# A change to a kernel

A Trainium2 kernel in Tile for eight cores. Each change is traced through the code before it is run; then its result is given, and at the end why.

## The inputs

From the reference program:

~~~python
D_MODEL = 1024
BATCH = 1
SEQ = 2048
DEPTH = 1
EXPAND = 2
D_MIX = EXPAND * D_MODEL
W_CONF = D_MIX // 2
W_HYENA = D_MIX - W_CONF
N_GROUPS_CONF = 8
N_GROUPS_HYENA = 8
CONF_KERNEL = 31
HYENA_ORDER = 2
HYENA_SHORT_KERNEL = 3
FILTER_EMB_DIM = 33
FILTER_ORDER = 64
FILTER_SIN_W = 1.0
DECAY_TARGET = 1e-2
FAST_DECAY_PCT = 0.3
SLOW_DECAY_PCT = 1.5
NORM_EPS = 1e-5
D_IN_PROJ = 3 * W_CONF + (HYENA_ORDER + 1) * W_HYENA + W_HYENA
SPLIT_IDX = [W_CONF, 2 * W_CONF, 3 * W_CONF, 3 * W_CONF + (HYENA_ORDER + 1) * W_HYENA]
kernel_name = "hybrid_conformer_hyena_block"
_first_inputs = setup_float32
_narrow_inputs = setup_float32
~~~

The reference program's inputs, by name, type and shape, before any split over the cores:

~~~text
x: bfloat16 [1, 2048, 1024]
norm_g: bfloat16 [1, 1024]
w_in: bfloat16 [1, 1024, 7168]
conf_dw_w: bfloat16 [1, 31, 1024]
conf_dw_b: bfloat16 [1, 1024]
conf_ln_g: bfloat16 [1, 1024]
conf_ln_b: bfloat16 [1, 1024]
hy_short_w: bfloat16 [1, 3, 3072]
hy_short_b: bfloat16 [1, 3072]
filt_w1: bfloat16 [1, 33, 64]
filt_b1: bfloat16 [1, 64]
filt_freq1: bfloat16 [1, 64]
filt_w2: bfloat16 [1, 64, 64]
filt_b2: bfloat16 [1, 64]
filt_freq2: bfloat16 [1, 64]
filt_w3: bfloat16 [1, 64, 64]
filt_b3: bfloat16 [1, 64]
filt_freq3: bfloat16 [1, 64]
filt_w_out: bfloat16 [1, 64, 2048]
hy_deltas: bfloat16 [1, 2, 1024]
hy_skip: bfloat16 [1, 1024]
hy_norm_g: bfloat16 [1, 1024]
w_out: bfloat16 [1, 2048, 1024]
final_g: bfloat16 [1024]
~~~

## The kernel

This version passes the check below. Lines that stand in the diff are not repeated here, as marked.

~~~python
import numpy as np
# ... lines 2 to 7 stand in the diff
AF = mybir.ActivationFunctionType
NPBF = ml_dtypes.bfloat16
EPS = 1e-5
WIN = 98
NWIN = 21
GROUPS = [list(range(8))]
def input_shard_spec():
    return {}
def _consts():
    b = np.arange(128)
    k1 = np.arange(128)
    th = 2 * np.pi * np.outer(b, k1) / 128
    th16 = 2 * np.pi * np.outer(b, 16 + 32 * k1) / 4096
    C, S, C16, S16 = np.cos(th), np.sin(th), np.cos(th16), np.sin(th16)
    dft = np.stack([C, S, -S, C16, -S16, C16.T, -S16.T], axis=1)
    F1 = np.zeros((128, 16, 2, 128))
    Fi = np.zeros((128, 16, 2, 128))
    a = np.arange(16)
    for g in range(16):
        for bl in range(8):
            for j in range(16):
                ph = 2 * np.pi * ((8 * g + bl) * j / 4096 + a * j / 32)
                F1[bl * 16 + a, g, 0, bl * 16 + j] = np.cos(ph)
                Fi[bl * 16 + j, g, 0, bl * 16 + a] = np.cos(ph) * (1 if j == 0 else 2) / 4096
                if j == 0:
                    F1[bl * 16 + a, g, 1, bl * 16] = (-1.0) ** a
                    Fi[bl * 16, g, 1, bl * 16 + a] = (-1.0) ** a / 4096
                else:
                    F1[bl * 16 + a, g, 1, bl * 16 + j] = -np.sin(ph)
                    Fi[bl * 16 + j, g, 1, bl * 16 + a] = -2 * np.sin(ph) / 4096
    n = np.arange(128)
    kre, kim = np.arange(65), np.arange(1, 64)
    D1 = np.concatenate([np.cos(2 * np.pi * np.outer(n, kre) / 128), -np.sin(2 * np.pi * np.outer(n, kim) / 128)], 1)
    D2 = np.concatenate([-np.sin(2 * np.pi * np.outer(n, kre) / 128), np.cos(2 * np.pi * np.outer(n, kim) / 128)], 1)
    D2[:, 0] = 0
    D2[:, 64] = 0
    ere = np.where((kre == 0) | (kre == 64), 1.0, 2.0)
    i = np.arange(WIN)
    DI = np.concatenate([ere[:, None] * np.cos(2 * np.pi * np.outer(kre, i) / 128), -2 * np.sin(2 * np.pi * np.outer(kim, i) / 128)], 0) * (0.5 / 128)
    jt = np.arange(31)
    GA = np.concatenate([np.cos(2 * np.pi * np.outer(jt, kre) / 128), np.cos(2 * np.pi * np.outer(jt, kim) / 128)], 1)
    GB = np.concatenate([-np.sin(2 * np.pi * np.outer(jt, kre) / 128), np.sin(2 * np.pi * np.outer(jt, kim) / 128)], 1)
    L = 2048
    q = np.arange(128)
    order = np.concatenate([128 * (q % 16) + 8 * g + q // 16 for g in range(16)])
    t = np.linspace(0.0, 1.0, L).astype(np.float32)
    w = (2.0 * np.pi / L) * np.arange(L)
    f = np.linspace(1e-4, 15, 16)
    z = np.concatenate([t[:, None], np.cos(w[:, None] * f), -np.sin(w[:, None] * f)], 1)
    zT = z[order].T.astype(np.float32)
    tn = -t[order].astype(np.float64)
    parts, rest = [], tn
    for _ in range(3):
        p = rest.astype(NPBF)
        parts.append(p)
        rest = rest - p.astype(np.float64)
    tn3 = np.stack(parts)
    eye = np.eye(128)
    center = eye - 1 / 128
    ones = np.full((128, 128), 1 / 128)
    cst = np.concatenate([dft.reshape(128, -1), D1, D2, DI, eye, center, ones], 1)
    return dict(
        F1=F1.reshape(128, -1).astype(NPBF), Fi=Fi.reshape(128, -1).astype(NPBF), cst=cst.astype(NPBF),
        GAB=np.concatenate([GA, GB], 1).astype(NPBF), zT=zT, tn3=tn3.astype(NPBF),
    )
def kernel(tc, ins, outs):
    nc = tc.nc
    out = outs[0]
    cn = {k: nc.inline_tensor(np.ascontiguousarray(v), name="cn_" + k) for k, v in _consts().items()}
    pid = nc.partition_id()
    def ch(n=128):
        return bass.ds(pid * n, n)
    with (
        tc.sbuf_pool(name="cp", bufs=1) as cp,
        tc.sbuf_pool(name="wk", bufs=2) as wk,
        tc.psum_pool(name="pm", bufs=4) as pm,
        tc.psum_pool(name="pf", bufs=4) as pf,
        tc.tile_pool(name="dr", bufs=1, space=bass.MemoryType.DRAM) as dr,
    ):
        def mmt(name="mm"):
            return pm.tile([128, 512], F32, name="mm", tag="mm")
        def fft_t():
            return pf.tile([128, 512], F32, name="ft", tag="ft")
        P0, P1 = "natural_log_exp_and_others", "silu_and_others"
        ph_state = dict(pre=None, ins=[])
        def after(x, y, sync=False):
            cls = mybir.DependencyClass.Sync if sync else mybir.DependencyClass.NoSync
            tc.add_manual_dep(x.ins, y.ins.name, mybir.DependencyInfo(cls, mybir.DependencyReason.DATA), reason="order")
        def act_phase(name):
            p = nc.scalar.preload_act_table_set(name)
            for i in ph_state["ins"]:
                after(p, i)
            if ph_state["pre"] is not None:
                after(p, ph_state["pre"])
            ph_state["pre"], ph_state["ins"] = p, []
        def act(*args, **kw):
            i = nc.scalar.activation(*args, **kw)
            after(i, ph_state["pre"])
            ph_state["ins"].append(i)
            return i
        act_phase(P0)
# ... lines 109 to 114 stand in the diff
        dft = cst[:, 0:896].rearrange("p (m k) -> p m k", m=7)
# ... lines 116 to 123 stand in the diff
        nc.scalar.dma_start(out=adl_b[:], in_=ins["hy_deltas"][:, :, ch()].broadcast_to([3, 2, 128]))
        epst = cp.tile([128, 1], F32, name="epst")
        nc.vector.memset(epst[:], EPS)
        zf = cp.tile([33, 256], F32, name="zf")
        nc.sync.dma_start(out=zf[:], in_=cn["zT"][:, bass.ds(pid * 256, 256)])
        fw_b = cp.tile([64, 192], BF, name="fw_b")
        nc.gpsimd.memset(fw_b[:, 0:64], 0.0)
        fp_b = cp.tile([64, 6], BF, name="fp_b")
        wall = cp.tile([128, 7, 8, 128], BF, name="wall")
        names = ["val", "gate", "cz", "x0", "x1", "v", "hz"]
        def load_w(nm):
            s = names.index(nm)
            return nc.sync.dma_start(
                out=wall[:, s],
                in_=ins["w_in"][0, :, bass.ds(pid * 128 + 1024 * s, 128)].rearrange("(k p) c -> p k c", p=128),
            )
        nc.sync.dma_start(out=fw_b[0:33, 0:64], in_=ins["filt_w1"][0])
        nc.sync.dma_start(out=fp_b[:, 0:1], in_=ins["filt_b1"][0].unsqueeze(1))
        nc.sync.dma_start(out=fp_b[:, 3:4], in_=ins["filt_freq1"][0].unsqueeze(1))
        load_w("v")
        load_w("x1")
        for l in (1, 2):
# ... lines 146 to 158 stand in the diff
                nc.vector.scalar_tensor_tensor(u[:], x_t[i][:, sl], ss[i][:], ngb[:, sl], AL.mult, AL.mult)
                pt = pf.tile([128, 512], BF, name="ftb", tag="ft")
                for k in range(4):
# ... lines 162 to 168 stand in the diff
            for e in range(2):
                g = 2 * gg + e
                nc.tensor.matmul(pe[:, 256 * e:256 * e + 256], lhsT=tn3[:, 128 * g:128 * g + 128], rhs=adl[:], start=True, stop=True)
            act(dc[:, gg], pe[:], AF.Exp)
        act_phase(P1)
        MAG = 1.5 * 2.0 ** 23
# ... lines 175 to 181 stand in the diff
            nc.vector.tensor_scalar(fpl[:, 1:2], fp_b[:, 3 + l:4 + l], 1.0 / (2 * np.pi), None, AL.mult)
            ps = fft_t()
            kk = 33 if l == 0 else 64
            nc.tensor.matmul(ps[:64, :256], lhsT=fw[:kk, :], rhs=prev[:], start=True, stop=True)
            u = wk.tile([64, 256], F32, name="mu", tag="xb")
            nc.vector.tensor_scalar(u[:], ps[:64, :256], fpl[:, 0:1], fpl[:, 1:2], AL.add, AL.mult)
            km = wk.tile([64, 256], F32, name="mk", tag="sq")
            nc.vector.tensor_scalar(km[:], u[:], MAG, None, AL.add)
            r = wk.tile([64, 256], F32, name="mr", tag="rs")
            nc.vector.scalar_tensor_tensor(r[:], km[:], MAG, u[:], AL.subtract, AL.subtract)
            nxt = h3 if l == 2 else wk.tile([64, 256], F32, name="mh", tag="sa")
            act(nxt[:], r[:], AF.Sin, scale=-6.283185)
            prev = nxt
        h3a = cp.tile([64, 8, 256], BF, name="h3a", tag="mixc")
        ua = [[cp.tile([128, 8, 4, 128], BF, name=f"ua{i}{kh}") for kh in range(2)] for i in range(2)]
        trig = {}
        with tc.collective(replica_groups=GROUPS, shared_outs=[h3a[:]] + [ua[i][kh][:] for i in range(2) for kh in range(2)], sems=5) as cc:
            incs = []
            for i in range(2):
                for kh in range(2):
                    incs.append(cc.remote_dma_broadcast_einops(ua[i][kh][:], uT[i][kh][:], remote_sem=cc.sems[2 * i + kh], repeat="R p k t -> S p R k t"))
                    trig[i, kh] = cc.last_trigger
            ih = cc.remote_dma_broadcast_einops(h3a[:], h3[:], remote_sem=cc.sems[4], repeat="R p a -> S p R a")
            for i in range(2):
                for kh in range(2):
                    cc.wait_inc(cc.sems[2 * i + kh], incs[2 * i + kh], acquire=[ua[i][kh][:]])
            cc.wait_inc(cc.sems[4], ih, acquire=[h3a[:]])
        def gated(dma, t):
            after(dma, t, sync=True)
# ... lines 211 to 221 stand in the diff
        gated(nc.sync.dma_start(out=F1[:], in_=cn["F1"][:, :].rearrange("p (g r m) -> p g r m", g=16, r=2)), trig[1, 0])
        for nm in ["val", "gate"]:
            gated(load_w(nm), trig[1, 0])
        gated(nc.sync.dma_start(out=cst[:, :NC1], in_=cn["cst"][:, :NC1]), trig[1, 0])
        cw = cp.tile([31, 128], BF, name="cw")
        gated(nc.sync.dma_start(out=cw[:], in_=ins["conf_dw_w"][0, :, ch()]), trig[1, 1])
        gab = cp.tile([31, 256], BF, name="gab")
# ... lines 229 to 234 stand in the diff
            return pr[:, 3 * j + s:3 * j + s + 1]
        def proj_k(ps, s, i, hh, ks):
            for k in ks:
                nc.tensor.matmul(
                    ps[:], lhsT=wall[:, s, k, :],
                    rhs=ua[i][k // 4][:, 4 * hh:4 * hh + 4, k % 4, :], start=(k == 0), stop=(k == 7),
                )
        def proj_ct(s, i, hh):
            ps = mmt()
            proj_k(ps, s, i, hh, range(8))
            return ps
        class Short:
            def __init__(self, nm, s3, tg):
                self.s, self.s3 = names.index(nm), s3
                self.p = cp.tile([128, 2050], BF, name="p_" + nm, tag="p_" + tg)
                self.h = cp.tile([128, 2048], BF, name="h_" + nm, tag="h_" + tg)
                nc.gpsimd.memset(self.p[:, 0:1], 0.0)
                nc.gpsimd.memset(self.p[:, 2049:2050], 0.0)
            def evac(self, c, ps):
                nc.scalar.activation(self.p[:, 1 + 512 * c:513 + 512 * c], ps[:], AF.Copy)
                nc.scalar.activation(self.h[:, 512 * c:512 * c + 512], ps[:], AF.Identity, scale=sw(1, self.s3), bias=pr[:, 9 + self.s3:10 + self.s3])
            def conv(self, half):
                sl = slice(0, 1023) if half == 0 else slice(1023, 2048)
                p, h = self.p, self.h
                nc.vector.scalar_tensor_tensor(h[:, sl], p[:, sl], sw(0, self.s3), h[:, sl], AL.mult, AL.add)
                nc.vector.scalar_tensor_tensor(h[:, sl], p[:, sl.start + 2:sl.stop + 2], sw(2, self.s3), h[:, sl], AL.mult, AL.add)
        sv, sx1 = Short("v", 2, "v"), Short("x1", 1, "x1")
        for i in range(2):
            tiles = [(q, c, mmt()) for q in (sv, sx1) for c in range(2)]
            for kh in range(2):
                for q, c, ps in tiles:
                    proj_k(ps, q.s, i, c, range(4 * kh, 4 * kh + 4))
            for q, c, ps in tiles:
                q.evac(2 * i + c, ps)
            for q in (sv, sx1):
                q.conv(i)
        z = cp.tile([128, 2048], BF, name="z")
        zo = z[:].rearrange("p (n a) -> p a n", a=16)
# ... lines 273 to 278 stand in the diff
            for e in range(2):
                g = 2 * gg + e
                nc.tensor.matmul(ph[:, 256 * e:256 * e + 256], lhsT=h3a[:, g // 2, 128 * (g % 2):128 * (g % 2) + 128],
                                 rhs=wfo[:].rearrange("f s c -> f (s c)"), start=True, stop=True)
# ... lines 283 to 309 stand in the diff
        def spec_re(ps, A, j0, off, w):
            sl = slice(off, off + w)
            lo = 1 if j0 == 0 else 0
            nc.tensor.matmul(ps[:], lhsT=C, rhs=A[:, 0, j0:j0 + 4, sl], start=True, stop=False)
            nc.tensor.matmul(ps[:, lo * 128:], lhsT=S, rhs=A[:, 1, j0 + lo:j0 + 4, sl], start=False, stop=True)
        def spec_im(ps, A, j0, off, w):
            sl = slice(off, off + w)
# ... lines 317 to 334 stand in the diff
            pt = pf.tile([128, 1024], BF, name="ftb", tag="ft")
# ... lines 336 to 342 stand in the diff
            for gg in range(4):
                ps = fft_t()
                for e in range(4):
                    g = 4 * gg + e
                    nc.tensor.matmul(ps[:, 128 * e:128 * e + 128], lhsT=F1[:, g, r, :], rhs=zT[:, g, :], start=True, stop=True)
# ... lines 348 to 353 stand in the diff
        def prod(sl):
            tt = nc.vector.tensor_tensor
            T1, T2 = T12[:, 0, :sl.stop - sl.start], T12[:, 1, :sl.stop - sl.start]
            tt(Yr[:, sl], Xr[:, sl], Kr[:, sl], AL.mult)
            tt(T1, Xi[:, sl], Ki[:, sl], AL.mult)
            tt(Yr[:, sl], Yr[:, sl], T1, AL.subtract)
            tt(Yi[:, sl], Xr[:, sl], Ki[:, sl], AL.mult)
            tt(T2, Xi[:, sl], Kr[:, sl], AL.mult)
            tt(Yi[:, sl], Yi[:, sl], T2, AL.add)
        for j0 in range(0, 16, 4):
            if j0 == 8:
                ps = fft_t()
                nc.tensor.matmul(ps[:, 0:128], lhsT=C16, rhs=A3[:, 1, 0, :], start=True, stop=True)
                nc.tensor.matmul(ps[:, 128:256], lhsT=nS16, rhs=A3[:, 1, 0, :], start=True, stop=True)
                evac(Xr[:, 16, :], ps[:, 0:128])
                evac(Xi[:, 16, :], ps[:, 128:256])
            ps = fft_t()
            spec_re(ps, A3, j0, 0, 128)
            evac(Xr[:, j0:j0 + 4, :].rearrange("p j c -> p (j c)"), ps[:])
            ps = fft_t()
            spec_im(ps, A3, j0, 0, 128)
            evac(Xi[:, j0:j0 + 4, :].rearrange("p j c -> p (j c)"), ps[:])
            if j0 == 4:
                prod(slice(0, 8))
        prod(slice(8, 17))
        B3 = cp.tile([128, 2, 16, 128], BF, name="B3", tag="A3")
        B2 = cp.tile([128, 2, 16, 128], BF, name="B2", tag="sd")
        bD = dr.tile([2, 16, 128, 128], BF, name="bD")
        for j0 in range(0, 16, 4):
            sl = slice(j0, j0 + 4)
            lo = 1 if j0 == 0 else 0
            ps = fft_t()
            nc.tensor.matmul(ps[:], lhsT=C, rhs=Yr[:, sl], start=True, stop=False)
            nc.tensor.matmul(ps[:], lhsT=nS, rhs=Yi[:, sl], start=False, stop=True)
            evac(B3[:, 0, sl].rearrange("p j c -> p (j c)"), ps[:])
            ps = fft_t()
            if lo:
                nc.tensor.matmul(ps[:, 0:128], lhsT=C16T, rhs=Yr[:, 16], start=True, stop=False)
                nc.tensor.matmul(ps[:, 0:128], lhsT=nS16T, rhs=Yi[:, 16], start=False, stop=True)
            sl1 = slice(j0 + lo, j0 + 4)
            nc.tensor.matmul(ps[:, 128 * lo:], lhsT=S, rhs=Yr[:, sl1], start=True, stop=False)
            nc.tensor.matmul(ps[:, 128 * lo:], lhsT=C, rhs=Yi[:, sl1], start=False, stop=True)
            evac(B3[:, 1, sl].rearrange("p j c -> p (j c)"), ps[:])
# ... lines 397 to 435 stand in the diff
        for w0 in range(0, NWIN, 4):
            n = min(4, NWIN - w0)
            for (D, Y, kx) in ((D1, YP, 0), (D2, YQ, 1)):
                ps = fft_t()
                nc.tensor.matmul(ps[:, :128 * n], lhsT=D, rhs=aw[:, w0:w0 + n, :], start=True, stop=True)
# ... lines 441 to 448 stand in the diff
        for w0 in range(0, NWIN, 5):
            n = min(5, NWIN - w0)
            t0 = WIN * w0
            T = min(WIN * n, 2048 - t0)
            chunks.append((t0, T))
            ps = fft_t()
            for e in range(n):
                W = min(WIN, T - WIN * e)
                nc.tensor.matmul(ps[:, WIN * e:WIN * e + W], lhsT=YP[:, w0 + e, :], rhs=DI[:, :W], start=True, stop=False)
                nc.tensor.matmul(ps[:, WIN * e:WIN * e + W], lhsT=YQ[:, w0 + e, :], rhs=DI[:, :W], start=False, stop=True)
            xb = wk.tile([128, 490], BF, name="xb")
            nc.scalar.activation(xb[:, :T], ps[:, :T], AF.Identity, bias=pr[:, 12:13])
            pc = fft_t()
            nc.tensor.matmul(pc[:, :T], lhsT=center, rhs=xb[:, :T], start=True, stop=True)
            sq = wk.tile([128, 490], BF, name="sq")
            nc.scalar.activation(sq[:, :T], pc[:, :T], AF.Square)
            pv = fft_t()
            nc.tensor.matmul(pv[:, :T], lhsT=ones, rhs=sq[:, :T], start=True, stop=True)
            ln = wk.tile([128, 490], F32, name="ln")
            act(ln[:, :T], pv[:, :T], AF.Ln, bias=epst[:])
# ... lines 469 to 500 stand in the diff
        yxv = yx[:].rearrange("p (a g b) -> p g b a", a=16, g=16)
        x0v = hx0[:].rearrange("p (a g b) -> p g b a", a=16, g=16)
        for g in range(16):
            if g % 4 == 0:
                ps = fft_t()
            e = g % 4
            for r in range(2):
                nc.tensor.matmul(ps[:, 128 * e:128 * e + 128], lhsT=B2[:, r, g, :], rhs=Fi[:, g, r, :], start=(r == 0), stop=(r == 1))
            nc.vector.tensor_tensor(yxv[:, g], ps[:, 128 * e:128 * e + 128].rearrange("p (b a) -> p b a", b=8), x0v[:, g], AL.mult)
        for c in range(4):
            sl = slice(512 * c, 512 * c + 512)
            sq = wk.tile([128, 512], BF, name="sqh", tag="sq")
            nc.scalar.activation(sq[:], yx[:, sl], AF.Square)
            pv = fft_t()
            nc.tensor.matmul(pv[:], lhsT=ones, rhs=sq[:], start=True, stop=True)
            ln = wk.tile([128, 512], F32, name="lnh", tag="ln")
            act(ln[:], pv[:], AF.Ln, bias=epst[:])
            rs = wk.tile([128, 512], BF, name="rsh", tag="rs")
            act(rs[:], ln[:], AF.Exp, scale=-0.5)
            gy = wk.tile([128, 512], BF, name="gy", tag="sa")
            nc.vector.tensor_tensor(gy[:], yx[:, sl], ghz[:, sl], AL.mult)
            nc.vector.tensor_tensor(mixh[:, sl], gy[:], rs[:], AL.mult)
        with tc.collective(replica_groups=GROUPS, shared_outs=[mha_t[:]], sems=2) as cc:
            for i in range(2):
                inc = cc.remote_dma_broadcast_einops(mha[i], mixh[:, 1024 * i:1024 * i + 1024], remote_sem=cc.sems[i], rearrange="R p (S t) -> S p R t")
                cc.wait_inc(cc.sems[i], inc, acquire=[mha[i]])
        def halves(t, d, tag):
            return [[cp.tile([128] + d, BF, name=f"{t}{i}{n}", tag=f"{tag}{i}{n}") for n in range(2)] for i in range(2)]
        ob = halves("ob", [512], "uT")
        oa = halves("oa", [8, 512], "ua")
        hs = [cp.tile([128, 1024], F32, name=f"hs{i}", tag=["YQ", "p_x1"][i]) for i in range(2)]
        fs = cp.tile([128, 2, 2], F32, name="fs")
        fr = cp.tile([128, 2], F32, name="fr")
        pso = [[mmt() for n in range(2)] for i in range(2)]
        for h in range(2):
            for i in range(2):
                for n in range(2):
                    src = (mca, mha)[h][i]
                    for k in range(8):
                        nc.tensor.matmul(pso[i][n][:], lhsT=src[:, k, :], rhs=wout[h][:, k, 512 * n:512 * n + 512], start=(h + k == 0), stop=(h + k == 8))
        for i in range(2):
            for n in range(2):
                sl = slice(512 * n, 512 * n + 512)
                nc.vector.tensor_tensor(hs[i][:, sl], pso[i][n][:], x_t[i][:, sl], AL.add)
                junk = wk.tile([128, 512], BF, name="junk", tag="ln")
                nc.scalar.activation(junk[:], hs[i][:, sl], AF.Square, accum_out=fs[:, i, n:n + 1])
                nc.vector.tensor_tensor(hs[i][:, sl], hs[i][:, sl], fgb[:, sl], AL.mult)
            nc.vector.tensor_tensor(fr[:, i:i + 1], fs[:, i, 0:1], fs[:, i, 1:2], AL.add)
            act(fr[:, i:i + 1], fr[:, i:i + 1], AF.Ln, scale=1.0 / 1024, bias=epst[:])
# ... lines 550 to 560 stand in the diff
~~~

## The check

Each version is built for the chip and then run in the instruction-level simulator with its race detector on. The run must end, and the outputs must be finite and agree with the reference within bounds. A version can fail by a data race, a semaphore race, a deadlock, NaN or inf, wrong values, a read of memory that it has not written, or a refusal by the build. The simulator fills memory that was never written with NaN and refuses most reads of bytes that still belong to an earlier tile. Tile gives a tile its slot at its first write; tiles of one tag take their slots in the order in which the code first writes them, while other ready work may be reordered; a deadlock over slots is found when the kernel is built. The race detector takes semaphore waits and drains, with what follows from them, as order. Queue order serves between TensorE's matmuls and transposes, except in the row-tile case below; on another engine it does not order a compute instruction's write after an earlier compute instruction's read, whatever the distance. It also counts as data races, when nothing orders them, two engines on one PSUM bank and 32-partition quadrant, reads included; two matmuls from different row tiles of one tiling mode into one bank and quadrant; and two Pool instructions in which different Q7 cores both read or both write the same 16 partitions, the cores being counted from each operand's start partition. A wait on an engine's compute instruction covers its earlier compute instructions. Most reads of SBUF or PSUM bytes last written under another tensor's name are refused, padding included.

## Change 1, to the kernel above

~~~diff
--- before.py
+++ after.py
@@ -2,6 +2,7 @@
 import ml_dtypes
 import concourse.bass as bass
 from concourse import mybir
+from concourse.libnrt import PhysicalAddress, get_dma_mask_from_physical, logical_to_physical_core_id
 BF = mybir.dt.bfloat16
 F32 = mybir.dt.float32
 AL = mybir.AluOpType
@@ -109,6 +110,8 @@
         x_t = [cp.tile([128, 1024], BF, name=f"x{i}") for i in range(2)]
         for i in range(2):
             nc.sync.dma_start(out=x_t[i][:], in_=ins["x"][0, bass.ds(pid * 128 + 1024 * i, 128), :])
+        ngb = cp.tile([128, 1024], BF, name="ngb")
+        nc.sync.dma_start(out=ngb[:], in_=ins["norm_g"][0:1, :].broadcast_to([128, 1024]))
         NC1 = 7 * 128 + 256 + WIN
         cst = cp.tile([128, NC1 + 384], BF, name="cst")
         nc.sync.dma_start(out=cst[:, NC1:], in_=cn["cst"][:, NC1:])
@@ -116,8 +119,6 @@
         D1, D2 = cst[:, 896:1024], cst[:, 1024:1152]
         DI = cst[:, 1152:1152 + WIN]
         ident, center, ones = (cst[:, NC1 + 128 * m:NC1 + 128 * m + 128] for m in range(3))
-        ngb = cp.tile([128, 1024], BF, name="ngb")
-        nc.scalar.dma_start(out=ngb[:], in_=ins["norm_g"][0:1, :].broadcast_to([128, 1024]))
         tn3 = cp.tile([3, 2048], BF, name="tn3")
         nc.scalar.dma_start(out=tn3[:], in_=cn["tn3"][:, :])
         adl_b = cp.tile([3, 2, 128], BF, name="adl_b")
@@ -146,13 +147,21 @@
             nc.sync.dma_start(out=fw_b[:, 64 * l:64 * l + 64], in_=ins[f"filt_w{l + 1}"][0])
             nc.sync.dma_start(out=fp_b[:, l:l + 1], in_=ins[f"filt_b{l + 1}"][0].unsqueeze(1))
             nc.sync.dma_start(out=fp_b[:, 3 + l:4 + l], in_=ins[f"filt_freq{l + 1}"][0].unsqueeze(1))
+        pb = cp.tile([128, 16], BF, name="pb")
+        nc.sync.dma_start(out=pb[:, 0:9], in_=ins["hy_short_w"][0].rearrange("j (s c) -> j s c", s=3)[:, :, ch()].rearrange("j s c -> c (j s)"))
+        nc.sync.dma_start(out=pb[:, 9:12], in_=ins["hy_short_b"][0].rearrange("(s c) -> s c", s=3)[:, ch()].rearrange("s c -> c s"))
+        for i, nm in enumerate(["conf_dw_b", "conf_ln_g", "conf_ln_b", "hy_norm_g"]):
+            nc.sync.dma_start(out=pb[:, 12 + i:13 + i], in_=ins[nm][0, ch()].unsqueeze(1))
         uT = [[cp.tile([128, 4, 128], BF, name=f"uT{i}{kh}") for kh in range(2)] for i in range(2)]
         ss = [cp.tile([128, 1], F32, name=f"ss{i}") for i in range(2)]
+        last = None
         for i in range(2):
             junk = wk.tile([128, 1024], BF, name="junk", tag="ln")
-            nc.scalar.activation(junk[:], x_t[i][:], AF.Square, accum_out=ss[i][:])
+            sq_i = nc.scalar.activation(junk[:], x_t[i][:], AF.Square, accum_out=ss[i][:])
+            if last is not None:
+                after(sq_i, last)
             act(ss[i][:], ss[i][:], AF.Ln, scale=1.0 / 1024, bias=epst[:])
-            act(ss[i][:], ss[i][:], AF.Exp, scale=-0.5)
+            last = act(ss[i][:], ss[i][:], AF.Exp, scale=-0.5)
             for kh in range(2):
                 u = wk.tile([128, 512], BF, name="un")
                 sl = slice(512 * kh, 512 * kh + 512)
@@ -162,7 +171,7 @@
                     nc.tensor.transpose(pt[:, 128 * k:128 * k + 128], u[:, 128 * k:128 * k + 128], ident)
                 nc.vector.tensor_copy(uT[i][kh][:].rearrange("p k t -> p (k t)"), pt[:])
         adl = cp.tile([3, 256], BF, name="adl")
-        act(adl[:], adl_b[:].rearrange("p s c -> p (s c)"), AF.Abs)
+        after(act(adl[:], adl_b[:].rearrange("p s c -> p (s c)"), AF.Abs), last)
         dc = cp.tile([128, 8, 512], F32, name="dc", tag="big")
         for gg in range(8):
             pe = fft_t()
@@ -175,7 +184,7 @@
         h3 = cp.tile([64, 256], BF, name="h3")
         prev = zf
         for l in range(3):
-            fw = wk.tile([64, 64], F32, name="fw")
+            fw = wk.tile([64, 64], F32, name="fw", bufs=1)
             nc.gpsimd.tensor_copy(fw[:], fw_b[:, 64 * l:64 * l + 64])
             fpl = wk.tile([64, 2], F32, name="fpl")
             nc.vector.tensor_copy(fpl[:, 0:1], fp_b[:, l:l + 1])
@@ -211,11 +220,6 @@
             return dma
         wfo = cp.tile([64, 2, 128], BF, name="wfo")
         gated(nc.sync.dma_start(out=wfo[:], in_=ins["filt_w_out"][0].rearrange("f (s c) -> f s c", s=2)[:, :, ch()]), trig[0, 1])
-        pb = cp.tile([128, 16], BF, name="pb")
-        gated(nc.sync.dma_start(out=pb[:, 0:9], in_=ins["hy_short_w"][0].rearrange("j (s c) -> j s c", s=3)[:, :, ch()].rearrange("j s c -> c (j s)")), trig[0, 1])
-        nc.sync.dma_start(out=pb[:, 9:12], in_=ins["hy_short_b"][0].rearrange("(s c) -> s c", s=3)[:, ch()].rearrange("s c -> c s"))
-        for i, nm in enumerate(["conf_dw_b", "conf_ln_g", "conf_ln_b", "hy_norm_g"]):
-            nc.sync.dma_start(out=pb[:, 12 + i:13 + i], in_=ins[nm][0, ch()].unsqueeze(1))
         skip = cp.tile([1, 128], BF, name="skip")
         gated(nc.sync.dma_start(out=skip[:], in_=ins["hy_skip"][0:1, ch()]), trig[0, 1])
         F1 = cp.tile([128, 16, 2, 128], BF, name="F1")
@@ -229,6 +233,9 @@
         gated(nc.sync.dma_start(out=gab[:], in_=cn["GAB"][:, :]), trig[1, 1])
         for nm in ["cz", "x0", "hz"]:
             gated(load_w(nm), trig[1, 1])
+        wout = [None, None]
+        def load_wout(i):
+            return nc.sync.dma_start(out=wout[i][:], in_=ins["w_out"][0, 1024 * i:1024 * i + 1024, :].rearrange("(k p) n -> p k n", p=128))
         pr = cp.tile([128, 16], F32, name="pr")
         nc.vector.tensor_copy(pr[:], pb[:])
         def sw(j, s):
@@ -273,6 +280,13 @@
         hvv, hxv = (q.h[:].rearrange("p (a n) -> p a n", a=16) for q in (sv, sx1))
         nc.vector.tensor_tensor(zo[:, 0:7], hvv[:, 0:7], hxv[:, 0:7], AL.mult)
         nc.vector.tensor_tensor(zo[:, 7:16], hvv[:, 7:16], hxv[:, 7:16], AL.mult)
+        cnt = [0]
+        def evac(dst, src):
+            cnt[0] += 1
+            if cnt[0] % 2:
+                nc.scalar.activation(dst, src, AF.Copy)
+            else:
+                nc.vector.tensor_copy(dst, src)
         sd = cp.tile([128, 16, 2, 128], BF, name="sd")
         for gg in range(8):
             ph = fft_t()
@@ -283,27 +297,8 @@
             hd = wk.tile([128, 2, 2, 128], BF, name="hd")
             nc.vector.tensor_tensor(hd[:].rearrange("p a s c -> p (a s c)"), ph[:], dc[:, gg], AL.mult)
             nc.gpsimd.tensor_tensor(sd[:, 2 * gg:2 * gg + 2, 0, :], hd[:, :, 0, :], hd[:, :, 1, :], AL.add)
-            nc.gpsimd.tensor_tensor(sd[:, 2 * gg:2 * gg + 2, 1, :], hd[:, :, 0, :], hd[:, :, 1, :], AL.subtract)
+            nc.vector.tensor_tensor(sd[:, 2 * gg:2 * gg + 2, 1, :], hd[:, :, 0, :], hd[:, :, 1, :], AL.subtract)
         nc.vector.tensor_tensor(sd[0:1, 0, 0, :], sd[0:1, 0, 0, :], skip[:], AL.add)
-        cnt = [0]
-        def evac(dst, src):
-            cnt[0] += 1
-            if cnt[0] % 2:
-                nc.scalar.activation(dst, src, AF.Copy)
-            else:
-                nc.vector.tensor_copy(dst, src)
-        fA3 = cp.tile([128, 2, 16, 256], BF, name="fA3", tag="big")
-        fD = dr.tile([2, 16, 128, 256], BF, name="fD")
-        for r in range(2):
-            for gg in range(8):
-                ps = fft_t()
-                for e in range(2):
-                    g = 2 * gg + e
-                    nc.tensor.matmul(ps[:, 256 * e:256 * e + 256], lhsT=F1[:, g, r, :], rhs=sd[:, g].rearrange("p s c -> p (s c)"), start=True, stop=True)
-                fa = wk.tile([128, 2, 256], BF, name="fa", bufs=3)
-                evac(fa[:].rearrange("p g c -> p (g c)"), ps[:])
-                nc.sync.dma_start(out=fD[r, 2 * gg:2 * gg + 2].rearrange("g p c -> p g c"), in_=fa[:])
-            nc.sync.dma_start(out=fA3[:, r], in_=fD[r].rearrange("g (b j) c -> (g b) (j c)", b=8).rearrange("b (j c) -> b j c", j=16))
         C, S, nS, C16, nS16, C16T, nS16T = (dft[:, m, :] for m in range(7))
         Kr = cp.tile([128, 17, 128], BF, name="Kr")
         Ki = cp.tile([128, 17, 128], BF, name="Ki")
@@ -317,18 +312,6 @@
             lo = 1 if j0 == 0 else 0
             nc.tensor.matmul(ps[:], lhsT=nS, rhs=A[:, 0, j0:j0 + 4, sl], start=True, stop=False)
             nc.tensor.matmul(ps[:, lo * 128:], lhsT=C, rhs=A[:, 1, j0 + lo:j0 + 4, sl], start=False, stop=True)
-        for j0 in range(0, 16, 4):
-            ps = fft_t()
-            spec_re(ps, fA3, j0, 0, 128)
-            evac(Kr[:, j0:j0 + 4, :].rearrange("p j c -> p (j c)"), ps[:])
-            ps = fft_t()
-            spec_im(ps, fA3, j0, 128, 128)
-            evac(Ki[:, j0:j0 + 4, :].rearrange("p j c -> p (j c)"), ps[:])
-        ps = fft_t()
-        nc.tensor.matmul(ps[:, 0:128], lhsT=C16, rhs=fA3[:, 1, 0, 0:128], start=True, stop=True)
-        nc.tensor.matmul(ps[:, 128:256], lhsT=nS16, rhs=fA3[:, 1, 0, 128:256], start=True, stop=True)
-        evac(Kr[:, 16, :], ps[:, 0:128])
-        evac(Ki[:, 16, :], ps[:, 128:256])
         zT = cp.tile([128, 16, 128], BF, name="zT")
         zv = z[:].rearrange("p (g m) -> p g m", g=16)
         for gg in range(2):
@@ -336,7 +319,7 @@
             for e in range(8):
                 nc.tensor.transpose(pt[:, 128 * e:128 * e + 128], zv[:, 8 * gg + e], ident)
             nc.vector.tensor_copy(zT[:, 8 * gg:8 * gg + 8, :].rearrange("p g c -> p (g c)"), pt[:])
-        A2 = cp.tile([128, 2, 16, 128], BF, name="A2", tag="sd")
+        A2 = cp.tile([128, 2, 16, 128], BF, name="A2", tag="woc")
         A3 = cp.tile([128, 2, 16, 128], BF, name="A3")
         aD = dr.tile([2, 16, 128, 128], BF, name="aD")
         for r in range(2):
@@ -348,6 +331,53 @@
                 evac(A2[:, r, 4 * gg:4 * gg + 4, :].rearrange("p g c -> p (g c)"), ps[:])
             nc.sync.dma_start(out=aD[r].rearrange("g p c -> p g c"), in_=A2[:, r])
             nc.sync.dma_start(out=A3[:, r], in_=aD[r].rearrange("g (b j) c -> (g b) (j c)", b=8).rearrange("b (j c) -> b j c", j=16))
+        fA3 = cp.tile([128, 2, 16, 256], BF, name="fA3", tag="big")
+        fD = dr.tile([2, 16, 128, 256], BF, name="fD")
+        for r in range(2):
+            for gg in range(8):
+                if gg % 2 == 0:
+                    fa = wk.tile([128, 4, 256], BF, name="fa")
+                ps = fft_t()
+                for e in range(2):
+                    g = 2 * gg + e
+                    nc.tensor.matmul(ps[:, 256 * e:256 * e + 256], lhsT=F1[:, g, r, :], rhs=sd[:, g].rearrange("p s c -> p (s c)"), start=True, stop=True)
+                e0 = 2 * (gg % 2)
+                evac(fa[:, e0:e0 + 2].rearrange("p g c -> p (g c)"), ps[:])
+                if gg % 2:
+                    nc.gpsimd.dma_start(out=fD[r, 2 * gg - 2:2 * gg + 2].rearrange("g p c -> p g c"), in_=fa[:])
+            nc.gpsimd.dma_start(out=fA3[:, r], in_=fD[r].rearrange("g (b j) c -> (g b) (j c)", b=8).rearrange("b (j c) -> b j c", j=16))
+        wout[0] = cp.tile([128, 8, 1024], BF, name="wout0", tag="woc")
+        load_wout(0)
+        aT = cp.tile([128, 16, 128], BF, name="aT", tag="p_v")
+        cD = dr.tile([15 + 2048 + 25, 128], BF, name="cD")
+        zr = cp.tile([25, 128], BF, name="zr")
+        nc.gpsimd.memset(zr[:], 0.0)
+        nc.gpsimd.dma_start(out=cD[0:15, :], in_=zr[0:15, :])
+        nc.gpsimd.dma_start(out=cD[2063:2088, :], in_=zr[:])
+        for i in range(2):
+            for h2 in range(4):
+                ps = mmt()
+                for e in range(2):
+                    R = 2 * h2 + e
+                    for k in range(8):
+                        nc.tensor.matmul(ps[:, 256 * e:256 * e + 256], lhsT=ua[i][k // 4][:, R, k % 4, :], rhs=wall[:, 0:2, k, :], start=(k == 0), stop=(k == 7))
+                pv = ps[:].rearrange("p (e s c) -> p e s c", e=2, s=2)
+                th = wk.tile([128, 2, 128], BF, name="th")
+                act(th[:], pv[:, :, 1, :], AF.Tanh, scale=0.5)
+                nc.vector.scalar_tensor_tensor(aT[:, 8 * i + 2 * h2:8 * i + 2 * h2 + 2, :], th[:], 1.0, pv[:, :, 0, :], AL.add, AL.mult)
+            nc.gpsimd.dma_start(out=cD[15 + 1024 * i:15 + 1024 * i + 1024, :].rearrange("(e p) c -> p e c", p=128), in_=aT[:, 8 * i:8 * i + 8])
+        for j0 in range(0, 16, 4):
+            ps = fft_t()
+            spec_re(ps, fA3, j0, 0, 128)
+            evac(Kr[:, j0:j0 + 4, :].rearrange("p j c -> p (j c)"), ps[:])
+            ps = fft_t()
+            spec_im(ps, fA3, j0, 128, 128)
+            evac(Ki[:, j0:j0 + 4, :].rearrange("p j c -> p (j c)"), ps[:])
+        ps = fft_t()
+        nc.tensor.matmul(ps[:, 0:128], lhsT=C16, rhs=fA3[:, 1, 0, 0:128], start=True, stop=True)
+        nc.tensor.matmul(ps[:, 128:256], lhsT=nS16, rhs=fA3[:, 1, 0, 128:256], start=True, stop=True)
+        evac(Kr[:, 16, :], ps[:, 0:128])
+        evac(Ki[:, 16, :], ps[:, 128:256])
         XY = cp.tile([128, 4, 17, 128], BF, name="XY", tag="big")
         Xr, Xi, Yr, Yi = (XY[:, m] for m in range(4))
         T12 = cp.tile([128, 2, 9, 128], BF, name="T12", tag="T12")
@@ -397,39 +427,24 @@
         for r in range(2):
             nc.sync.dma_start(out=bD[r].rearrange("g (b j) c -> (g b) (j c)", b=8).rearrange("b (j c) -> b j c", j=16), in_=B3[:, r])
             nc.sync.dma_start(out=B2[:, r], in_=bD[r].rearrange("g p c -> p g c"))
-        aT = cp.tile([128, 16, 128], BF, name="aT", tag="p_v")
-        cD = dr.tile([15 + 2048 + 25, 128], BF, name="cD")
-        zr = cp.tile([25, 128], BF, name="zr")
-        nc.gpsimd.memset(zr[:], 0.0)
-        nc.sync.dma_start(out=cD[0:15, :], in_=zr[0:15, :])
-        nc.sync.dma_start(out=cD[2063:2088, :], in_=zr[:])
-        for i in range(2):
-            for h2 in range(4):
-                ps = mmt()
-                for e in range(2):
-                    R = 2 * h2 + e
-                    for k in range(8):
-                        nc.tensor.matmul(ps[:, 256 * e:256 * e + 256], lhsT=ua[i][k // 4][:, R, k % 4, :], rhs=wall[:, 0:2, k, :], start=(k == 0), stop=(k == 7))
-                pv = ps[:].rearrange("p (e s c) -> p e s c", e=2, s=2)
-                th = wk.tile([128, 2, 128], BF, name="th")
-                act(th[:], pv[:, :, 1, :], AF.Tanh, scale=0.5)
-                nc.vector.scalar_tensor_tensor(aT[:, 8 * i + 2 * h2:8 * i + 2 * h2 + 2, :], th[:], 1.0, pv[:, :, 0, :], AL.add, AL.mult)
-            nc.sync.dma_start(out=cD[15 + 1024 * i:15 + 1024 * i + 1024, :].rearrange("(e p) c -> p e c", p=128), in_=aT[:, 8 * i:8 * i + 8])
+        Fi = cp.tile([128, 16, 2, 128], BF, name="Fi", tag="F1")
+        nc.sync.dma_start(out=Fi[:], in_=cn["Fi"][:, :].rearrange("p (g r m) -> p g r m", g=16, r=2))
+        fgb = cp.tile([128, 1024], BF, name="fgb", tag="ngb")
+        nc.sync.dma_start(out=fgb[:], in_=ins["final_g"][:].unsqueeze(0).broadcast_to([128, 1024]))
         aw = cp.tile([128, NWIN, 128], BF, name="aw")
         for w0, w1 in ((0, 10), (10, NWIN)):
             base = cD[WIN * w0:WIN * w0 + 128, :]
             src = bass.AP(tensor=base.tensor, offset=base.offset, ap=[[128, 128], [128 * WIN, w1 - w0], [1, 128]])
-            nc.sync.dma_start(out=aw[:, w0:w1], in_=src)
+            nc.gpsimd.dma_start(out=aw[:, w0:w1], in_=src)
         KA = cp.tile([128, 2, 128], BF, name="KA")
         ps = fft_t()
         nc.tensor.matmul(ps[:, 0:128], lhsT=gab[:, 0:128], rhs=cw[:], start=True, stop=True)
         nc.tensor.matmul(ps[:, 128:256], lhsT=gab[:, 128:256], rhs=cw[:], start=True, stop=True)
         evac(KA[:].rearrange("p s c -> p (s c)"), ps[:, 0:256])
-        def silu_proj(nm, tag):
+        def raw_proj(nm, tag):
             t = cp.tile([128, 2048], BF, name="s_" + nm, tag=tag)
             for c in range(4):
-                ps = proj_ct(names.index(nm), c // 2, c % 2)
-                act(t[:, 512 * c:512 * c + 512], ps[:], AF.Silu)
+                evac(t[:, 512 * c:512 * c + 512], proj_ct(names.index(nm), c // 2, c % 2)[:])
             return t
         YP = cp.tile([128, NWIN, 128], BF, name="YP", tag="p_x1")
         YQ = cp.tile([128, NWIN, 128], BF, name="YQ")
@@ -441,8 +456,6 @@
                 nc.vector.tensor_tensor(Y[:, w0:w0 + n, :], ps[:, :128 * n].rearrange("p (w c) -> p w c", w=n),
                                         KA[:, kx, :].unsqueeze(1).broadcast_to([128, n, 128]), AL.mult)
         mixc = cp.tile([128, 2048], BF, name="mixc", tag="mixc")
-        s_cz = silu_proj("cz", "zT")
-        ghz = silu_proj("hz", "tn3")
         yn = cp.tile([128, 2048], BF, name="yn")
         act_phase(P0)
         chunks = []
@@ -469,32 +482,31 @@
             rs = wk.tile([128, 490], BF, name="rs")
             act(rs[:, :T], ln[:, :T], AF.Exp, scale=-0.5)
             nc.vector.tensor_tensor(yn[:, t0:t0 + T], pc[:, :T], rs[:, :T], AL.mult)
-        act_phase(P1)
-        for t0, T in chunks:
-            sa = wk.tile([128, 490], BF, name="sa")
-            act(sa[:, :T], yn[:, t0:t0 + T], AF.Silu, scale=pr[:, 13:14], bias=pr[:, 14:15])
-            nc.vector.tensor_tensor(mixc[:, t0:t0 + T], sa[:, :T], s_cz[:, t0:t0 + T], AL.mult)
-        act_phase(P0)
-        mca = [cp.tile([128, 8, 128], BF, name=f"mca{i}") for i in range(2)]
-        mha_t = cp.tile([128, 2, 8, 128], BF, name="mha", tag="T12")
-        mha = [mha_t[:, i] for i in range(2)]
-        with tc.collective(replica_groups=GROUPS, shared_outs=[t[:] for t in mca], sems=2) as cc:
-            for i in range(2):
-                inc = cc.remote_dma_broadcast_einops(mca[i][:], mixc[:, 1024 * i:1024 * i + 1024], remote_sem=cc.sems[i], rearrange="R p (S t) -> S p R t")
-                cc.wait_inc(cc.sems[i], inc, acquire=[mca[i][:]])
-        Fi = cp.tile([128, 16, 2, 128], BF, name="Fi", tag="F1")
-        nc.sync.dma_start(out=Fi[:], in_=cn["Fi"][:, :].rearrange("p (g r m) -> p g r m", g=16, r=2))
-        wout = [cp.tile([128, 8, 1024], BF, name=f"wout{i}", tag=["woc", "big"][i]) for i in range(2)]
-        for i in range(2):
-            nc.sync.dma_start(out=wout[i][:], in_=ins["w_out"][0, 1024 * i:1024 * i + 1024, :].rearrange("(k p) n -> p k n", p=128))
-        fgb = cp.tile([128, 1024], BF, name="fgb", tag="ngb")
-        nc.sync.dma_start(out=fgb[:], in_=ins["final_g"][:].unsqueeze(0).broadcast_to([128, 1024]))
+        s_cz = raw_proj("cz", "zT")
         sx0 = Short("x0", 0, "v")
         for c in range(4):
             sx0.evac(c, proj_ct(sx0.s, c // 2, c % 2))
         for c in range(2):
             sx0.conv(c)
         hx0 = sx0.h
+        ghz = raw_proj("hz", "tn3")
+        act_phase(P1)
+        act(s_cz[:], s_cz[:], AF.Silu)
+        for t0, T in chunks:
+            sa = wk.tile([128, 490], BF, name="sa")
+            act(sa[:, :T], yn[:, t0:t0 + T], AF.Silu, scale=pr[:, 13:14], bias=pr[:, 14:15])
+            nc.vector.tensor_tensor(mixc[:, t0:t0 + T], sa[:, :T], s_cz[:, t0:t0 + T], AL.mult)
+        act(ghz[:], ghz[:], AF.Silu)
+        act_phase(P0)
+        mca = [cp.tile([128, 8, 128], BF, name=f"mca{i}") for i in range(2)]
+        mha_t = cp.tile([128, 2, 8, 128], BF, name="mha", tag="T12")
+        mha = [mha_t[:, i] for i in range(2)]
+        with tc.collective(replica_groups=GROUPS, shared_outs=[t[:] for t in mca], sems=2) as cc:
+            for i in range(2):
+                inc = cc.remote_dma_broadcast_einops(mca[i][:], mixc[:, 1024 * i:1024 * i + 1024], remote_sem=cc.sems[i], rearrange="R p (S t) -> S p R t")
+                cc.wait_inc(cc.sems[i], inc, acquire=[mca[i][:]])
+        wout[1] = cp.tile([128, 8, 1024], BF, name="wout1", tag="big")
+        load_wout(1)
         nc.vector.tensor_scalar(ghz[:], ghz[:], pr[:, 15:16], None, AL.mult)
         mixh = cp.tile([128, 2048], BF, name="mixh", tag="h_x1")
         yx = cp.tile([128, 2048], BF, name="yx", tag="z")
@@ -550,11 +562,25 @@
             act(fr[:, i:i + 1], fr[:, i:i + 1], AF.Exp, scale=-0.5)
             for n in range(2):
                 nc.vector.tensor_scalar(ob[i][n][:], hs[i][:, 512 * n:512 * n + 512], fr[:, i:i + 1], None, AL.mult)
-        with tc.collective(replica_groups=GROUPS, shared_outs=[oa[i][n][:] for i in range(2) for n in range(2)], sems=4) as cc:
+        with tc.collective(replica_groups=GROUPS, shared_outs=[oa[i][n][:] for i in range(2) for n in range(2)], sems=2) as cc:
+            for i in range(2):
+                for arm in tc.SwitchCoreId([mybir.EngineType.Pool], n=512):
+                    me = arm.logical % 8
+                    node = arm.node_id_4
+                    to = PhysicalAddress.from_phys(logical_to_physical_core_id(arm.logical - me, node), node_id=node)
+                    def engines(r):
+                        src = logical_to_physical_core_id(arm.logical - me + r, node)
+                        return get_dma_mask_from_physical(src, to.phys)
+                    if me == 0:
+                        cc.wait_entry_barrier(synchronizes=[oa[i][0][:], oa[i][1][:]])
+                        total = sum(2 * bin(engines(r)).count("1") for r in range(1, 8))
+                        cc.wait_inc(cc.sems[i], total, acquire=[oa[i][0][:], oa[i][1][:]])
+                    else:
+                        for n in range(2):
+                            cc.remote_dma(oa[i][n][:, me, :], ob[i][n][:], remote_sem=cc.sems[i], pid=to.pnc, routing_id=to.rid, dma_engine_mask=engines(me))
+        with tc.If(pid == 0):
             for i in range(2):
                 for n in range(2):
-                    inc = cc.remote_dma_broadcast_einops(oa[i][n][:], ob[i][n][:], remote_sem=cc.sems[2 * i + n], repeat="R p d -> S p R d")
-                    cc.wait_inc(cc.sems[2 * i + n], inc, acquire=[oa[i][n][:]])
-        for i in range(2):
-            for n in range(2):
-                nc.sync.dma_start(out=out[0, 1024 * i:1024 * i + 1024, 512 * n:512 * n + 512].rearrange("(r p) d -> p r d", p=128), in_=oa[i][n][:])
+                    cols = slice(512 * n, 512 * n + 512)
+                    nc.sync.dma_start(out=out[0, 1024 * i:1024 * i + 128, cols], in_=ob[i][n][:])
+                    nc.sync.dma_start(out=out[0, 1024 * i + 128:1024 * i + 1024, cols].rearrange("(r p) d -> p r d", p=128), in_=oa[i][n][:, 1:8, :])
~~~

### Trace

1. The diff, hunk by hunk.
- Import of three address helpers.
- `ngb` load moves from the scalar queue to sync, earlier.
- `pb` and its six loads move up, and the first of them loses its gate.
- `last` adds NoSync order between ScalarE instructions.
- `fw` gets `bufs=1`.
- `wout` becomes a list with a loader.
- `evac` is defined earlier; the `sd` subtract moves from Pool to VectorE.
- The fA3 block moves after A3. `fa` becomes [128,4,256] with 2 buffers, and its DMAs go to gpsimd.
- `A2` takes tag "woc"; `wout[0]` follows in that tag.
- The aT/cD block moves up and the Kr/Ki block moves down; cD DMAs go to gpsimd.
- `Fi` and `fgb` load earlier.
- `silu_proj` becomes `raw_proj` plus in-place Silu; `sx0` moves up.
- `wout[1]` takes tag "big" after the first mix collective.
- The final broadcast becomes a gather to core 0, and only core 0 stores `out`.

2. Space. Growth: `fa` goes from 3 × 1024 to 2 × 2048 bytes (+1024), `fw` from 512 to 256 (−256), net +768. The total is formable, padded to 32 bytes.
- `cp`, first part: x 4096, ngb 2048, cst 3296, tn3 4096, adl_b 512, epst 32, zf 1024, fw_b 384, fp_b 32, wall 14336, pb 32, uT 4096, ss 64, adl 512, big 17408 (XY), h3 512, mixc 4096, ua 32768: 89344.
- Next: wfo 512, skip 256, F1 8192, cw 256, gab 512, pr 64, p_v 4128, h_v 4096, p_x1 5376, h_x1 4096, z 4096, sd 8192, Kr and Ki 8704: 48480.
- Next: zT 4096, A3 8192, woc 16384, zr 256, T12 4608, aw 5376, KA 512, YQ 5376, yn 4096, mca 4096, fs and fr 64: 53056.
- `wk`: two of un 1024, ln 2048, fpl 32, xb, sq, rs, sa 1024 each, hd 1024, th 512, fa 2048, which is 21568, plus fw 256: 21824.
- Sum 212704. The Trainium skill's SBUF page gives about 208 KiB usable. It fits with about 130 bytes left. Close, but inside; `fw` at one buffer is part of why.

3. Does `fw` with one slot deadlock? Trip l=0 writes fw on Pool and a matmul reads it; l=1's copy waits for that matmul, which depends on `prev`, fw and an `ft` slot that an earlier tile frees. Trip 2 is the same. No cycle.

4. Do the `last` edges form a cycle? `after(sq_i, last)` puts the i=1 Square behind the i=0 Exp, and Abs goes behind the i=1 Exp. All are on ScalarE in code order and the table edges point the same way, so the chain is acyclic. The data dependencies carry their own waits.

5. Tag sequences.
- "woc": A2 is written by evac, read by two aD DMAs, then `load_wout(0)` writes wout0. The sync queue issues the aD stores first, so the release precedes.
- "sd": sd, then B2. The last sd reads are the fA3 matmuls, before B2's DMA.
- "big": dc, fA3, XY, wout1. The Kr/Ki block still precedes `prod` and XY. XY's last reads are the B3 matmuls; wout1 is loaded far later.
- "p_v": sv.p, aT, sx0.p. sx0's Pool memsets wait for the aT stores, earlier on the same queue.
- "F1": the fA3 and A3 matmuls finish before Fi.
- "zT" and "tn3" reuse 4096-byte slots after the A3 matmuls and the dc matmuls.
No later tile is needed to release an earlier one.

6. `fa` by hand: gg=0 allocates and evac writes [0:2]; gg=1 writes [2:4] and the DMA sends groups 0 to 3 (`2*gg-2` = 0 to 4). gg=7 sends 12 to 16. One half comes from ScalarE and one from VectorE; the DMA reads both, so it depends on both. The third tile waits for the first DMA. fA3 reads fD[r] after four stores, with tracked dependencies on the DRAM tile. Groups 0..15 are covered for r=0 and 1.

7. `sd`: Pool writes s=0 and VectorE writes s=1, disjoint bytes; both only read `hd`. Pool has no PSUM operand. The skip add reads [0:1,0,0], written by Pool, so a cross-engine wait follows. All operands are SBUF bf16.

8. cD on gpsimd: rows 0:15 and 2063:2088 from zr, and 15+1024i for the body. Together these cover 0..2087. aw's last window starts at 98·20 = 1960 and ends at 2088. All rows are written. The Trainium skill says DMAs on one queue do not order each other; the aw read depends on cD through the DRAM tile, a completion wait and not queue position. aT for i=1 is slots 8..15, matching the tile.

9. `raw_proj`: evac fills four 512-column chunks, ending at 2048; pm has four slots, each freed by its evac. In-place Silu reads all 2048 columns and so waits for both engines. mixc multiplies by the Silu'd `s_cz`, since Silu is written before the loop. ghz is Silu'd before the `pr[:,15:16]` scaling, so values are unchanged apart from a bf16 rounding of the input. Could the Silu run under the wrong table? Both use `act`, tied to P1, and P0 waits for them. Copy and Identity outside `act` are fillers in every set, by the skill's ScalarE page.

10. pb early: its columns 0:9, 9:12, 12:16 are all written before `pr` copies 16 columns. The gate protected no data; the inputs are constant.

11. The final gather. Core r sends `ob[i][n]` into core 0's `oa[i][n][:, me, :]`, two DMAs per i on sems[i]. Core 0 waits for `total = sum(2 * popcount)` for r=1..7, with the same `engines(r)` mask as sender r's. Can another increment meet the wait? Each i has its own semaphore and only the full total is awaited, so partial completions cannot pass it. This follows the skill's DMA page, where each participating engine posts its increment.

12. Could a sender overwrite core 0's `ua` while projections still read it? oa shares those tags. `shared_outs` names oa and core 0 calls `wait_entry_barrier(synchronizes=...)`. How `remote_dma` waits on the senders' side is not in the printed lines; nothing printed shows that wait missing.

13. Reads: core 0 reads `oa[:, 1:8, :]`, exactly the sent slots, and its own rows from `ob`. Row r's block is 1024i+128r, agreeing with the x load. oa slot 0 is never written and never read. Acquire covers both oa halves before the sync DMAs. Other cores leave `out` unwritten; whether the check reads them is not printed, and the deliberate `tc.If(pid == 0)` suggests one output from core 0.

14. Weighing. Tags, orders, ranges and counts close. The narrowest place is space, about 130 bytes inside. The riskiest new access is the senders' write into core 0's `oa`, closed for the reader by `cc.wait_inc(cc.sems[i], total, acquire=...)` and for the slot by the entry barrier. The forecast is a pass, with doubt left over the hand-written gather.

Verdict before the run: it passes the check (chance of passing: 70 in 100).

### Result

The version passed the check.

## Why change 1 passed

A near version deadlocked:

~~~text
concourse.bass_interp.DeadlockException: Deadlock detected!
Tile Fi_943 (needed by I-944, InstDMACopy from kernel.py::430) is waiting for a slot of tag 'F1' of pool 'cp' (bufs=1); all of that tag's slots are held by F1_303.
Tile A2_507 (needed by I-515, InstActivation from kernel.py::288) is waiting for a slot of tag 'sd' of pool 'cp' (bufs=1); all of that tag's slots are held by sd_426.
Tile ft_536 (needed by I-537, InstMatmult from kernel.py::331) is waiting for a slot of tag 'ft' (without tag= or offset=, a tile's tag is its name) of pool 'pf' (bufs=4); all of that tag's slots are held by ft_510, ft_516, ft_522, ft_528.
[cut]
~~~

From that version to this one:

~~~diff
--- before.py
+++ after.py
@@ -234,8 +234,7 @@
         for nm in ["cz", "x0", "hz"]:
             gated(load_w(nm), trig[1, 1])
-        wout = [cp.tile([128, 8, 1024], BF, name="wout0"), None]
+        wout = [None, None]
         def load_wout(i):
             return nc.sync.dma_start(out=wout[i][:], in_=ins["w_out"][0, 1024 * i:1024 * i + 1024, :].rearrange("(k p) n -> p k n", p=128))
-        gated(load_wout(0), trig[1, 1])
         pr = cp.tile([128, 16], F32, name="pr")
         nc.vector.tensor_copy(pr[:], pb[:])
@@ -321,5 +320,5 @@
                 nc.tensor.transpose(pt[:, 128 * e:128 * e + 128], zv[:, 8 * gg + e], ident)
             nc.vector.tensor_copy(zT[:, 8 * gg:8 * gg + 8, :].rearrange("p g c -> p (g c)"), pt[:])
-        A2 = cp.tile([128, 2, 16, 128], BF, name="A2", tag="sd")
+        A2 = cp.tile([128, 2, 16, 128], BF, name="A2", tag="woc")
         A3 = cp.tile([128, 2, 16, 128], BF, name="A3")
         aD = dr.tile([2, 16, 128, 128], BF, name="aD")
@@ -348,4 +347,6 @@
                     nc.gpsimd.dma_start(out=fD[r, 2 * gg - 2:2 * gg + 2].rearrange("g p c -> p g c"), in_=fa[:])
             nc.gpsimd.dma_start(out=fA3[:, r], in_=fD[r].rearrange("g (b j) c -> (g b) (j c)", b=8).rearrange("b (j c) -> b j c", j=16))
+        wout[0] = cp.tile([128, 8, 1024], BF, name="wout0", tag="woc")
+        load_wout(0)
         aT = cp.tile([128, 16, 128], BF, name="aT", tag="p_v")
         cD = dr.tile([15 + 2048 + 25, 128], BF, name="cD")
~~~

The likeliest place to break was moving the filter transform behind the z transform. `sd` is still read by the filter matmuls (`rhs=sd[:, g]`), which now stand after the loop that fills `A2`. The line that keeps it right is `A2 = cp.tile([128, 2, 16, 128], BF, name="A2", tag="woc")`.

The near version kept `tag="sd"` there. Its message shows two links of the cycle, and the code gives the rest: `A2_507` waits for the slot held by `sd_426`. I-515, an activation, is likely the first `evac` into `A2`. Without it the four `pf` buffers `ft_510`, `ft_516`, `ft_522`, `ft_528` stay full, and `ft_536` cannot start; by the id spacing it is likely the z loop's fifth tile, r=1. The filter matmuls take their `ft` tiles later still, so `sd` is never released. `Fi_943` waiting on `F1_303` is a consequence, since those matmuls also read F1.

The rule, stated under the check, is that a tag's tiles are first written in code order; the message shows the result. In "woc" the order is `A2`, then `wout0`, and `A2` is freed by its `aD` stores, which need nothing later. In the earlier kernel `tag="sd"` was safe because the `fA3` block preceded `A2`.

On a chip. No chip run of this version is shown, and a pass in the simulator leaves that open.

The trace in hindsight. The forecast was right. Step 5 decided it: it ordered "woc" and "sd" and found that no later tile is needed to release an earlier one. It did not say why `A2` had to leave "sd".

Step 5 is false in "The sync queue issues the aD stores first, so the release precedes": issue order puts a later DMA's write after an earlier one's read only within one ring, and these DMAs may be spread over several engines. `load_wout(0)` may write the slot only once the `aD` stores have read `A2`; across engines that takes a wait, which Tile generates. Under "p_v" the words "earlier on the same queue" give no order either: the memsets are held by Tile's wait for the `aT` stores to complete.

Step 11's "Core 0 waits for `total`" is loose. As called here, `cc.wait_inc` only declares the count and holds no engine. What waits is the later reads of the `oa` buffers named in `acquire=`; those stand after the arms join, so they wait for the largest count over the arms.

Step 2 recounts exactly: 89344 + 48480 + 53056 + 21824 = 212704, under the about 208 KiB; the build confirms it fits.

The pass settles, for the check, step 12's doubt about the senders' wait and step 13's about cores that leave `out` unwritten. Both rested on unprinted behaviour.

To carry over. When a block that reads a tile is moved behind another block, check every tag that the second block shares with that tile: a new tile may not need a slot whose last reader now comes later, behind the same few PSUM buffers.
